# A change to a kernel

A Trainium2 kernel in raw Bass. Each change is traced through the code before it is run; then its result is given, and at the end why.

## The inputs

From the reference program:

~~~python
D_MODEL = 2048
BATCH = 1
SEQ = 256
DEPTH = 1
GRID_W = 64
CTX_LEN = 256
EPS = 1e-6
N_MOD = 6
D_MIX = D_MODEL
D_FOURIER = D_MIX // 2
N_FOURIER_GROUPS = 4
FOURIER_GROUP = D_FOURIER // N_FOURIER_GROUPS
D_SSM = D_MIX - D_FOURIER
SSM_HEAD_DIM = 64
SSM_HEADS = D_SSM // SSM_HEAD_DIM
SSM_GROUPS = 2
SSM_STATE = 128
SSM_CONV = 3
SSM_CHUNK = 128
D_BC = SSM_GROUPS * SSM_STATE
D_XBC = D_SSM + 2 * D_BC
OFF_Z = D_FOURIER
OFF_XBC = OFF_Z + D_SSM
OFF_DT = OFF_XBC + D_XBC
D_IN_PROJ = OFF_DT + 2 * SSM_HEADS
PEER_HEADS = 8
PEER_TOPK = 16
PEER_N_KEYS = 128
PEER_EXPERTS = PEER_N_KEYS * PEER_N_KEYS
PEER_KEY_DIM = 128
PEER_HALF = PEER_KEY_DIM // 2
PEER_TOKEN_BLOCK = 128
kernel_name = 'fourier_ssd_peer_hybrid_dit'
~~~

The reference program's inputs, by name, type and shape:

~~~text
x: float32 [1, 256, 2048]
c: float32 [1, 2048]
ctx: float32 [1, 256, 2048]
c_ctx: float32 [2048]
w_mod: float32 [1, 2048, 12288]
b_mod: float32 [1, 12288]
g_pre_mix: float32 [1, 2048]
g_post_mix: float32 [1, 2048]
g_pre_ffn: float32 [1, 2048]
g_post_ffn: float32 [1, 2048]
w_in: float32 [1, 2048, 3616]
w_fmix: float32 [1, 4, 256, 256]
conv_w: float32 [1, 3, 1536]
conv_b: float32 [1, 1536]
dt_bias_f: float32 [1, 16]
dt_bias_b: float32 [1, 16]
a_log_f: float32 [1, 16]
a_log_b: float32 [1, 16]
d_skip_f: float32 [1, 16]
d_skip_b: float32 [1, 16]
ssm_norm_w: float32 [1, 1024]
w_out: float32 [1, 2048, 2048]
w_query: float32 [1, 2048, 1024]
sub_keys_1: float32 [1, 8, 128, 64]
sub_keys_2: float32 [1, 8, 128, 64]
expert_u: float32 [1, 16384, 2048]
expert_v: float32 [1, 16384, 2048]
~~~

## The kernel

This version passes the check below. Parts that the changes do not touch are left out, as marked.

~~~python
from contextlib import ExitStack
import concourse.bass as bass
from concourse import mybir
F32 = mybir.dt.float32
U32 = mybir.dt.uint32
ALU = mybir.AluOpType
ACT = mybir.ActivationFunctionType
AX = mybir.AxisListType
P = 128
D = 2048
KT = D // P
NQ = 512
EPS = 1e-6
HEADS, HD = 16, 64
OFF_XBC, OFF_DT = 2048, 3584
XBLK, BBLK, NBLK = 8, 10, 12
GROUPS = 4
PH = 8
TOPK = 16
NKEYS = 128
UNITS = 2 * PH
# ... lines 22 to 26 left out
MASKED = -1e30
LOWEST = -3.0e38
C_C, C_CTX, C_BMOD, C_GPM, C_GQM, C_GPF, C_GQF, C_CW, C_CB, C_NW = 0, 16, 32, 128, 144, 160, 176, 192, 228, 240
NCOL = 248
K_ID, K_ONE, K_TU, K_TL, K_MF, K_MB = range(6)
NCST = 6
KIB = 256
RING = ([("scale", n) for n in range(4)]
        + [("in", OFF_XBC + n * NQ) for n in range(3)]
        + [("in", n * NQ) for n in range(4)]
        + [("out", n * NQ) for n in range(4)]
        + [("query", n * NQ) for n in range(2)])
R_XBC, R_FZ, R_OUT, R_QUERY = 4, 7, 11, 15
AHEAD = 4
SHIFTS = 8
SHIFT_AFTER = [3, 2, 3]
# ... lines 43 to 51 stand in the diff
          cols_in, rows_in, cst_in, dft_in, iota_in, out):
    with ExitStack() as ctx:
        arena = ctx.enter_context(nc.sbuf_tensor("arena", [P, 207 * KIB], F32))
        PS = ctx.enter_context(nc.psum_tensor("PS", [P, 8, NQ], F32))
        def sem(name):
            return ctx.enter_context(nc.semaphore(name))
        def at(kib, words):
            assert int(kib * KIB) + words <= 207 * KIB
            return arena[:, int(kib * KIB):int(kib * KIB) + words]
# ... lines 61 to 65 left out
        dt_raw, dt_abs, dt, adt, cum, wst, ecum, dec = [at(72 + 0.5 * i, 128) for i in range(8)]
# ... lines 67 to 71 left out
        AT = at(84, 1024).rearrange("p (b n) -> p b n", b=2)
        catF = at(88, 2048).rearrange("p (k t) -> p k t", k=8)
# ... lines 74 to 80 stand in the diff
        xs = at(136, 4096).rearrange("p (t c) -> p t c", t=4)
        brow = at(152, 1024).rearrange("p (t g n) -> p t g n", t=4, g=2)
        BT = at(156, 1024).rearrange("p (g t) -> p g t", g=2)
# ... lines 84 to 89 left out
        Grow = [at(96, D), at(104, D), at(170, D), at(162, D)]
# ... lines 91 to 99 left out
        cst = at(184, NCST * P).rearrange("p (m n) -> p m n", m=NCST)
        misc = at(187.5, 896)
        temp = at(191, 16 * KIB)
        modrow = [temp[:, 512 * i:512 * i + 512] for i in range(2)]
        s2pad = temp[:, 1032:1544].rearrange("p (k c) -> p k c", c=32)
        convin = [temp[:, 516 * i:516 * i + 516].rearrange("p (s t) -> p s t", s=2) for i in range(2)]
        convmid = [temp[:, 1032 + 512 * i:1544 + 512 * i].rearrange("p (s t) -> p s t", s=2) for i in range(2)]
        convout = [temp[:, 2056 + 512 * i:2568 + 512 * i].rearrange("p (s t) -> p s t", s=2) for i in range(2)]
# ... lines 108 to 114 stand in the diff
        cand, cand_cut = ex[:, 640:896], ex[:, 896:1152]
        used = [0]
        def small(n, space=misc, dtype=F32):
            a = used[0]
            used[0] += n
            assert used[0] <= 896
            return space.bitcast(dtype)[:, a:a + n] if dtype != F32 else space[:, a:a + n]
        cols = small(NCOL)
        s2 = small(2 * KT).rearrange("p (k c) -> p k c", c=2)
# ... lines 124 to 131 stand in the diff
        xsq, fsq, fss = small(2), small(8), small(2)
        warm = small(1)
        nmax = small(2)
        esum = small(2)
        beta = small(2 * AHEAD).rearrange("p (b s) -> p b s", s=2)
        fixed = small(48)
# ... lines 138 to 152 left out
        ident, ones = cst[:, K_ID, :], cst[:, K_ONE, :]
        def dth(v):
            return v.rearrange("p (d t h) -> p d t h", d=2, t=4)
# ... lines 156 to 159 left out
        small_in = sem("small_in")
        row_in = [sem(f"row_in{t}") for t in range(4)]
        mid_in, late_in = sem("mid_in"), sem("late_in")
        keys_in = sem("keys_in")
        ring_in = [sem(f"ring_in{s}") for s in range(2)]
        piece_in = [sem(f"piece_in{i}") for i in range(2)]
        tail_in = [sem(f"tail_in{s}") for s in range(MORE_TAILS)]
        act_order, dve_order, pool_order = sem("act_order"), sem("dve_order"), sem("pool_order")
        s2_ready, ssq_ready, var_ready, std_ready = sem("s2_ready"), sem("ssq_ready"), sem("var_ready"), sem("std_ready")
        xn_ready, xt_ps, ht_evac = sem("xn_ready"), sem("xt_ps"), sem("ht_evac")
        mod_ps, modrow_evac, modT_ps, ht_mod = sem("mod_ps"), sem("modrow_evac"), sem("modT_ps"), sem("ht_mod")
        pads, s2pad_ready = sem("pads"), sem("s2pad_ready")
        shift_in = [sem(f"shift_in{s}") for s in range(3)]
        shf_ready, betapart_ready = sem("shf_ready"), sem("betapart_ready")
        shift_ps, ht_shift, beta_ps, beta_ready = sem("shift_ps"), sem("ht_shift"), sem("beta_ps"), sem("beta_ready")
        xbc_ps, convin_evac, convmid_ready, cv_ready = sem("xbc_ps"), sem("convin_evac"), sem("convmid_ready"), sem("cv_ready")
        tr_ps, row_evac = sem("tr_ps"), sem("row_evac")
        tail_used, col_ps = sem("tail_used"), sem("col_ps")
# ... lines 178 to 190 stand in the diff
            "h2T_ps", "h2T_evac", "q_ps", "q_evac", "keys_zero", "sc_ps", "sc_evac")]
        u_in = [sem(f"u_in{s}") for s in range(NU)]
        v_in = [sem(f"v_in{s}") for s in range(NU)]
        early_in = [sem(f"early_in{s}") for s in range(EARLY)]
        nmax_ready, eexp_ready, idx_ready, gate_ready = sem("nmax_ready"), sem("eexp_ready"), sem("idx_ready"), sem("gate_ready")
        u_used, v_used, coef_ready, pool_go = sem("u_used"), sem("v_used"), sem("coef_ready"), sem("pool_go")
        gelu_ready, esum_ready, coef_done, route_copy, route_step, dve_go = [sem(n) for n in (
            "gelu_ready", "esum_ready", "coef_done", "route_copy", "route_step", "dve_go")]
        tailc_ready, dtpart_ready = sem("tailc_ready"), sem("dtpart_ready")
        acc_ps, fsq_ready, out_ready, out_done = [sem(n) for n in (
            "acc_ps", "fsq_ready", "out_ready", "out_done")]
        block = ctx.enter_context(nc.Block())
        def chain(eng, order):
            count = [0]
            def step(ins):
                count[0] += 1
                ins.then_inc(order, 1)
                eng.wait_ge(order, count[0])
# ... lines 209 to 229 left out
        def _(sp):
            wide = {"in": w_in, "out": w_out, "query": w_query}
            def ring_load(j):
                i = j - 2
                if i >= R_OUT:
                    sp.wait_ge(wo_ps, 2 * (i - R_OUT + 1))
                elif i >= R_FZ:
                    sp.wait_ge(h_ps, 2 * (i - R_FZ + 1))
                elif i == R_XBC:
                    sp.wait_ge(beta_ps, 1)
                elif i > R_XBC:
                    sp.wait_ge(xbc_ps, 4 * (i - R_XBC + 1))
                elif j == R_XBC + 1:
                    sp.wait_ge(shift_ps, SHIFTS)
                elif i >= 0:
                    sp.wait_ge(mod_ps, i + 1)
                name, c0 = RING[j]
                if name == "scale":
                    src = w_mod[4 * P * c0:4 * P * (c0 + 1), D:2 * D].rearrange("(k p) n -> p k n", p=P)
                    for i in range(PIECES):
                        sp.dma_start(wmod_slot[j % 2][:, i:i + 1], src[:, i:i + 1]).then_inc(ring_in[j % 2], 16)
                    return
                src = wide[name].rearrange("(k p) n -> p k n", p=P)[:, :, c0:c0 + NQ]
                for i in range(PIECES):
                    part = slice(i * KT // PIECES, (i + 1) * KT // PIECES)
                    sp.dma_start(wring[j % 2][:, part], src[:, part]).then_inc(piece_in[min(i, 1)] if j == R_XBC else ring_in[j % 2], 16)
            for dst, src in ((cols, cols_in), (cst[:, 0:K_TU], cst_in[:, 0:K_TU]), (rowv, rows_in.to_broadcast([P, 128])), (fixed, iota_in)):
                sp.dma_start(dst, src).then_inc(small_in, 16)
            ring_load(0)
            for t in range(2):
                sp.dma_start(xrow[t], x[t * P:(t + 1) * P, :]).then_inc(row_in[t], 16)
            ring_load(1)
            for t in range(2):
                sp.dma_start(ctxrow[t], ctx_in[t * P:(t + 1) * P, :]).then_inc(row_in[2 + t], 16)
            for j in range(2, R_XBC + 1):
                ring_load(j)
            for i in range(SHIFTS):
                if i >= 3:
                    sp.wait_ge(shift_ps, i - 2)
                elif i:
                    sp.wait_ge(mod_ps, 4)
                else:
                    sp.wait_ge(xt_ps, 16)
                src = w_mod[2 * P * i:2 * P * (i + 1), 0:D].rearrange("(k p) n -> p k n", p=P)
                sp.dma_start(shift_slot[i % 3], src).then_inc(shift_in[i % 3], 16)
            ring_load(R_XBC + 1)
            sp.wait_ge(xn_ready, 2)
            sp.dma_start(dtw, w_in.rearrange("(k p) n -> p k n", p=P)[:, :, OFF_DT:OFF_DT + 32]).then_inc(mid_in, 16)
            sp.dma_start(cst[:, K_TU:], cst_in[:, K_TU:]).then_inc(mid_in, 16)
            for j in range(R_XBC + 2, R_FZ + 1):
# ... lines 280 to 298 stand in the diff
                sp.wait_ge(out_ready, i + 1)
                sp.dma_start(out[t * P:(t + 1) * P, part], xrow[t][:, part]).then_inc(out_done, 16)
            sp.wait_ge(out_done, 2 * PARTS * 16)
        @block.gpsimd
        def _(pool):
# ... lines 304 to 308 left out
            def tail_load(s, half, k, slots=tail_slot):
                src = w_mod[bass.ds(k * P, P), bass.ds(half * 1024 + 4096, 1024)]
                nc.gpsimd.dma_start(slots[s], src).then_inc(tail_in[s], 16)
            pool.wait_ge(shift_ps, SHIFTS)
            for k in range(KT):
                if k >= MORE_TAILS:
                    pool.wait_ge(tail_used, k - MORE_TAILS + 1)
                tail_load(k % MORE_TAILS, 0, k)
            with pool.Fori(1, 4) as half:
                for k in range(KT):
                    pool.wait_ge(tail_used, half * KT + (k - MORE_TAILS + 1))
# ... lines 320 to 353 left out
            for k in range(KT):
                if k >= TAILS:
                    pool.wait_ge(tail_used, 4 * KT + k - TAILS + 1)
                tail_load(k % TAILS, 4, k, tail_late)
            pool.wait_ge(yg_ready, 2)
            pool.wait_ge(y_ps, 2)
            with pool.Fori(5, 8) as half:
                for k in range(KT):
                    pool.wait_ge(tail_used, half * KT + (k - TAILS + 1))
                    pool.sem_inc(pool_go, 1)
                    tail_load(k % TAILS, half, k)
            pool.wait_ge(col_ps, 5)
# ... lines 366 to 370 left out
            pool.wait_ge(col_ps, 8)
            for n in range(2 * TOPK):
                if n % TOPK == 0:
                    pool.wait_ge(idx_ready, n // TOPK + 1)
                if n == EARLY - 1:
                    pool.wait_ge(h2_ready, 2)
# ... lines 377 to 383 stand in the diff
                    if first and u == 0 and j == NU - EARLY:
                        eng.wait_ge(u_used, 2 * TOPK)
# ... lines 386 to 402 left out
        def _(act):
            step = chain(act, act_order)
            A = nc.scalar.activation
            act.wait_ge(small_in, 16 * N_SMALL)
            A(s2[:, :, 0], cols[:, C_C:C_C + KT], ACT.Silu).then_inc(s2_ready, 1)
# ... lines 408 to 454 left out
            def rows_out(b):
                act.wait_ge(tr_ps, b + 1)
                src = PS[:, 2 + b % 2, :].rearrange("p (t c) -> p t c", t=4)
                dst = xs[:, :, b * P:(b + 1) * P] if b < XBLK else brow[:, :, b - XBLK, :]
                A(dst, src, ACT.Copy).then_inc(row_evac, 1)
            for b in range(NBLK + 2):
# ... lines 461 to 466 left out
                if b == DT_AT + 1:
                    act.wait_ge(dt_ps, 1)
                    A(dtpart, PS[:, 7, :], ACT.Copy).then_inc(dtpart_ready, 1)
                    act.wait_ge(dtabs_ready, 1)
                    step(A(dt_abs, dt_abs, ACT.Exp))
                    step(A(rowv[:, 32:64], rowv[:, 32:64], ACT.Exp))
                    A(dt_abs, dt_abs, ACT.Ln, bias=1.0).then_inc(ln_ready, 1)
                if b == DT_AT + 3:
                    act.wait_ge(cum_ps, 1)
                    A(cum, PS[:, 6, 0:128], ACT.Copy).then_inc(cum_ready, 1)
                    act.wait_ge(cum_ready, 1)
                    A(ecum, cum, ACT.Exp).then_inc(dec_ready, 1)
# ... lines 479 to 484 stand in the diff
                    act.wait_ge(tail_used, 4 * KT)
                act.wait_ge(h_ps, j + 1)
                dst = (frow if j < 4 else zrow)[t][:, c * NQ:(c + 1) * NQ]
                A(dst, PS[:, j % 2, :], ACT.Copy if j < 4 else ACT.Silu).then_inc(h_evac, 1)
# ... lines 489 to 494 stand in the diff
            fz_out(0)
            act.wait_ge(st_ps, 1)
            A(SFA.rearrange("p (a b) -> p a b", a=2), PS[:, 6:8, :], ACT.Copy).then_inc(st_used, 1)
# ... lines 498 to 500 left out
            act.wait_ge(st_ps, 3)
            A(SBA.rearrange("p (a b) -> p a b", a=2), PS[:, 6:8, :], ACT.Copy).then_inc(st_used, 1)
# ... lines 503 to 508 stand in the diff
            fz_out(7)
            def pq_out(g):
# ... lines 511 to 513 left out
                A(PQ, PS[:, 0:2, :], ACT.Copy).then_inc(pq_evac, 1)
            def at_out(g):
                act.wait_ge(at_ps, g + 1)
                A(AT, PS[:, 2:4, :], ACT.Copy).then_inc(at_evac, 1)
            def yf_out(g):
                act.wait_ge(yf_ps, g + 1)
                A(catF[:, 2 * g:2 * g + 2, :], PS[:, 4, :].rearrange("p (b t) -> p b t", b=2), ACT.Copy).then_inc(yf_evac, 1)
            def y_squares(c):
                act.wait_ge(yg_ready, c + 1)
                for g in range(2):
                    A(zrow[c][:, g * NQ:(g + 1) * NQ], yssm[c][:, g * NQ:(g + 1) * NQ], ACT.Square,
                      accum_out=gsq[:, 2 * c + g:2 * c + g + 1]).then_inc(gsq_ready, 1)
# ... lines 526 to 534 left out
            def wo_out(n, t):
                act.wait_ge(wo_ps, 2 * n + t + 1)
                ps = PS[:, (n % 2) * 2 + t, :]
# ... lines 538 to 546 stand in the diff
            def x1_norm(t):
                act.wait_ge(x1_ready, t + 1)
# ... lines 549 to 551 left out
            act.wait_ge(yt_ps, 2)
            act.wait_ge(tail_used, 5 * KT)
# ... lines 554 to 561 stand in the diff
            y_norm(1)
            def h2T_out(t):
                for q in range(4):
                    act.wait_ge(h2T_ps, 4 * t + q + 1)
                    A(h2T[t][:, 4 * q:4 * q + 4, :], PS[:, q, :].rearrange("p (k t) -> p k t", k=4),
                      ACT.Copy).then_inc(h2T_evac, 1)
            def scores_out(u):
                act.wait_ge(sc_ps, u + 1)
                if u % PH == 0:
                    act.wait_ge(h2_ready, 2) if u else act.wait_ge(x1_ready, 2)
                A(scores[:, u, :], PS[:, 6 + u % 2, 0:256], ACT.Copy).then_inc(sc_evac, 1)
# ... lines 573 to 576 left out
            for u in range(UNITS):
                t, h = divmod(u, PH)
                act.wait_ge(q_ps, u + 1)
                A(qT[:, h, t * P:(t + 1) * P], PS[:, 4 + u % 2, 0:P], ACT.Copy).then_inc(q_evac, 1)
                if u != 1:
                    scores_out(max(u - 1, 0))
                if u == 0:
# ... lines 584 to 593 stand in the diff
                    if g == 0:
                        eng.wait_ge(gate_ready, u + 1)
                    A(gelu[:, p, GR * g:GR * g + GR], dots[:, p, GR * g:GR * g + GR], ACT.Gelu).then_inc(gelu_ready, 1)
                    eng.wait_ge(gelu_ready, u * (TOPK // GR) + g + 1)
                    for j in range(GR * g, GR * g + GR):
                        A(coef[:, p, j:j + 1], gelu[:, p, j:j + 1], ACT.Copy, scale=gate[:, p, j:j + 1]).then_inc(coef_done, 1)
                    eng.wait_ge(coef_done, u * TOPK + GR * (g + 1))
                    for j in range(GR * g, GR * g + GR):
                        if not (type(u) is int and u * TOPK + j < 8):
                            eng.wait_ge(v_used, u * TOPK + (j - 7))
                        A(diag_slot[j % 8], ident, ACT.Copy, scale=coef[:, p, j:j + 1]).then_inc(coef_ready, 1)
                    if g == 1 and not (type(u) is int and u in (0, UNITS - 1)):
                        softmax_exp(u + 1, 1 - p)
            def after_block(eng, blk):
                if blk:
                    A(warm, ones[:, 0:1], ACT.Sqrt)
                for b in range(4):
                    eng.wait_ge(acc_ps, 3 * blk + b + 1) if b < 3 else eng.wait_ge(v_used, (blk + 1) * PH * TOPK)
# ... lines 612 to 617 left out
        def _(dve):
            step = chain(dve, dve_order)
# ... lines 620 to 625 stand in the diff
            ts(rstd, ssq, 1.0 / D, EPS, ALU.mult, ALU.add).then_inc(var_ready, 1)
            dve.wait_ge(std_ready, 1)
            step(V.reciprocal(rstd, rstd))
            for t in range(4):
                if t >= 2:
                    dve.wait_ge(xt_ps, 4 * (t - 1))
                ts(xn[t % 2], (xrow + ctxrow)[t], rstd[:, t:t + 1], None, ALU.mult).then_inc(xn_ready, 1)
# ... lines 633 to 643 left out
            for k in range(KT):
                for s in range(2):
                    ts(hT[:, s, k, :], hT[:, s, k, :], scl[:, s, k:k + 1], None, ALU.mult).then_inc(ht_mod, 1)
# ... lines 647 to 651 left out
            def tail_tiles(n0, n1):
                for n in range(n0, n1):
                    half, k = divmod(n, KT)
                    slot = n % (MORE_TAILS if half < 4 else TAILS)
                    times = n // MORE_TAILS + 1 if half < 4 else 4 * KT // MORE_TAILS + (n - 4 * KT) // TAILS + 1
                    dve.wait_ge(tail_in[slot], 16 * times)
                    acc, tile = tail_acc[half], (tail_late if half == 4 else tail_slot)[slot]
                    if k == 0:
                        if half in (2, 3, 7):
                            dve.wait_ge(col_ps, {2: 1, 3: 2, 7: 6}[half])
                        if half == 4:
                            dve.wait_ge(st_ps, 6)
                        ins = ts(acc, tile, s2[:, k, 0:1], None, ALU.mult)
                    else:
                        ins = stt(acc, tile, s2[:, k, 0:1], acc, ALU.mult, ALU.add)
                    ins.then_inc(tail_used, 1)
                    dve.wait_ge(tail_used, n + 1)
            def conv(b):
# ... lines 670 to 673 left out
                src, mid = convin[b % 2], convmid[b % 2][:, 0:ns, :]
# ... lines 675 to 680 left out
            for k in range(KT):
                for s in range(2):
                    ts(hT[:, s, k, :], hT[:, s, k, :], shf[:, s, k:k + 1], None, ALU.add).then_inc(ht_shift, 1)
                if k == KT // 2 - 1:
                    dve.wait_ge(beta_ps, 2)
                    V.tensor_copy(beta, PS[:, 6, 0:P].rearrange("p (b s) -> p b s", b=AHEAD)[:, :, 0:2]).then_inc(beta_ready, 1)
            for b in range(NBLK):
                conv(b)
                if b == DT_AT + 1:
# ... lines 690 to 694 left out
                    stt(dt_abs, dt_raw, -1.0, dt_raw, ALU.mult, ALU.min).then_inc(dtabs_ready, 1)
                    dve.wait_ge(ln_ready, 1)
                    step(stt(dt, dt_raw, 0.0, dt_abs, ALU.max, ALU.add))
                    for d in range(2):
                        ea = rowv[:, 32 + 16 * d:48 + 16 * d].unsqueeze(1).to_broadcast([P, 4, HEADS])
                        stt(dth(adt)[:, d], dth(dt)[:, d], -1.0, ea, ALU.mult, ALU.mult).then_inc(adt_ready, 1)
                if b == DT_AT + 3:
                    dve.wait_ge(cum_ready, 1)
                    tt(wst, PS[:, 6, 128:256], cum, ALU.subtract).then_inc(dif_ready, 1)
                    dve.wait_ge(dec_ready, 3)
                    tt(wst, wst, dt, ALU.mult).then_inc(wst_ready, 1)
# ... lines 706 to 722 stand in the diff
                dve.wait_ge(e_ready, i + 1)
                dve.wait_ge(gt_evac, 1)
                e4 = E[d].rearrange("p (g h l) -> p g h l", g=2, h=8)
                for g in range(2):
                    gt = GT[:, g, c, :].unsqueeze(1).to_broadcast([P, 8, P])
                    tt(e4[:, g], e4[:, g], gt, ALU.mult).then_inc(m_ready, 1)
            def st_update(n, new, old):
# ... lines 730 to 733 left out
                tt(n2, n2, PS[:, 6:8, :], ALU.add).then_inc(st_used, 1)
                dve.wait_ge(st_used, n + 1)
            def y_add(c):
                dve.wait_ge(y_ps, c + 1)
                dve.wait_ge(y_init, c + 1)
                y2 = yssm[c].rearrange("p (a b) -> p a b", a=2)
                tt(y2, y2, PS[:, 6:8, :], ALU.add).then_inc(y_used, 1)
                dve.wait_ge(y_used, c + 1)
            def o_add(i):
                c, d = divmod(i, 2)
                dve.wait_ge(o_ps, i + 1)
                tt(heads(R[:, 0:1024]), PS[:, 6:8, :].rearrange("p b (h c) -> p (b h) c", c=HD),
                   per_head(ecum, d, c), ALU.mult).then_inc(o_used, 1)
# ... lines 747 to 750 left out
            def y_gate(c):
                dve.wait_ge(h_evac, 8)
                tt(yssm[c], yssm[c], zrow[c], ALU.mult).then_inc(yg_ready, 1)
                if c:
                    tail_tiles(64, 80)
                dve.wait_ge(gsq_ready, 2 * c + 2)
                rs = grs[:, 2 * c:2 * c + 2]
                ts(rs, gsq[:, 2 * c:2 * c + 2], 1.0 / NQ, EPS, ALU.mult, ALU.add).then_inc(gvar_ready, 1)
                dve.wait_ge(gstd_ready, c + 1)
                step(V.reciprocal(rs, rs))
                for g in range(2):
# ... lines 762 to 774 stand in the diff
            d_make(1)
# ... lines 776 to 785 stand in the diff
            d_make(3)
            m_make(3)
# ... lines 788 to 794 left out
            def yt_out(c):
                dve.wait_ge(yt_ps, c + 1)
                nw = cols[:, C_NW:C_NW + 8].unsqueeze(2).to_broadcast([P, 8, P])
                src = PS[:, 2 + 4 * c:4 + 4 * c, :].rearrange("p b (k t) -> p (b k) t", t=P)
# ... lines 799 to 823 stand in the diff
                dve.wait_ge(wo_evac, 7 + t)
                r = yss[:, t:t + 1]
# ... lines 826 to 832 stand in the diff
            def x1_variance(t):
                dve.wait_ge(xsq_ready, t + 1)
                ts(xsq[:, t:t + 1], xsq[:, t:t + 1], 1.0 / D, EPS, ALU.mult, ALU.add).then_inc(xvar_ready, 1)
            def h2_make(t):
# ... lines 837 to 846 stand in the diff
            def top16(vals, inds, src, cut, go):
                go(V.max(vals[:, 0:8], src))
                go(V.max_index(inds[:, 0:8], vals[:, 0:8], src))
                go(V.match_replace(cut, vals[:, 0:8], src, LOWEST))
                go(V.max(vals[:, 8:16], cut))
                go(V.max_index(inds[:, 8:16], vals[:, 8:16], cut))
# ... lines 853 to 860 left out
            def pick_keys(eng, u, p):
                eng.wait_ge(sc_evac, u + 1 if type(u) is int and u <= 1 else UNITS)
# ... lines 863 to 866 left out
                V.tensor_copy(s_cur.unsqueeze(1), scores[:, u:u + 1, :] if type(u) is int else scores[:, bass.ds(u, 1), :]).then_inc(route_copy, 1)
# ... lines 868 to 920 left out
            def after_block(eng, blk):
                f = fss[:, blk:blk + 1]
                eng.wait_ge(fsq_ready, 4 * (blk + 1))
                step(V.tensor_reduce(f, fsq[:, 4 * blk:4 * blk + 4], AX.X, ALU.add))
# ... lines 925 to 931 stand in the diff
                    tt(xrow[blk][:, part], xrow[blk][:, part], h2row[blk][:, part], ALU.add).then_inc(out_ready, 1)
            pick_keys(dve, 0, 0)
# ... lines 934 to 938 left out
        def _(pe):
            M = nc.tensor.matmul
# ... lines 941 to 1012 left out
            def back_transposes(b):
                pe.wait_ge(cv_ready, b + 1)
                pe.wait_ge(row_evac, b - 1) if b >= 2 else pe.wait_ge(convin_evac, b + 3)
                src = convout[b % 2].rearrange("p s t -> p (s t)") if b < XBLK else BT[:, b - XBLK, :]
# ... lines 1017 to 1026 left out
            for b in range(NBLK + 2):
# ... lines 1028 to 1039 left out
                if b == DT_AT:
                    pe.wait_ge(mid_in, 32)
                    for i in range(4):
                        for j in range(4):
                            k = 4 * i + j
                            ins = M(PS[32 * j:32 * j + 32, 7, :].rearrange("p (s t) -> p s t", s=2), dtw[:, k, :], hT[:, :, k, :],
                                    start=(i == 0), stop=(i == 3), tile_position=(0, 32 * j))
                    ins.then_inc(dt_ps, 1)
                if b == DT_AT + 1:
                    pe.wait_ge(dtpart_ready, 1)
# ... lines 1050 to 1055 stand in the diff
                    M(PS[:, 6, 64:128], cst[:, K_TL, :], adt[:, 64:128], start=True, stop=True)
                    M(PS[:, 6, 128:256], ones, adt, start=True, stop=True).then_inc(cum_ps, 1)
                if b in (7, 9, 11):
                    column_sums((b - 7) // 2)
            def half_chunk(j):
                c, t = divmod(j, 2)
                ring_wait(R_FZ + c)
                pe.wait_ge(h_evac, j - 1) if j >= 2 else pe.wait_ge(convin_evac, NBLK)
                for k in range(KT):
# ... lines 1065 to 1077 stand in the diff
                pe.wait_ge(st_used, n) if n else pe.wait_ge(gt_evac, 1)
                if n == 0:
# ... lines 1080 to 1086 left out
            def y_inside(c):
                pe.wait_ge(w_ready, 6 if c == 0 else 10)
                pe.wait_ge(m_ready, 4 * c + 4)
# ... lines 1090 to 1094 left out
                ins.then_inc(y_ps, 1)
            def y_state(i):
# ... lines 1097 to 1103 left out
                ins.then_inc(o_ps, 1)
            def pq(g):
# ... lines 1106 to 1110 left out
                for b in range(2):
                    for m, k in ((0, 0), (0, 1), (2, 0), (2, 1)):
                        ins = M(PS[:, b, 256 * (m // 2):256 * (m // 2) + 256], dft[:, k, m, b * P:(b + 1) * P],
# ... lines 1114 to 1120 stand in the diff
                        ins = M(PS[:, 2 + b, :].rearrange("p (m n) -> p m n", m=2), frow[k][:, ch:ch + P], dft[:, k, 0:2, :],
                                start=(k == 0), stop=(k == 1))
                ins.then_inc(at_ps, 1)
            def yf_make(g):
                pe.wait_ge(at_evac, g + 1)
# ... lines 1126 to 1128 left out
                for b in range(2):
                    for n, (m, k) in enumerate(((0, 0), (0, 1), (1, 0), (1, 1))):
                        ins = M(PS[:, 4, 256 * b:256 * b + 256], PQ[:, k, 256 * m + P * b:256 * m + P * b + P],
                                AT[:, k, 256 * m:256 * m + 256], start=(n == 0), stop=(n == 3))
                ins.then_inc(yf_ps, 1)
            def y_transposes(c):
                pe.wait_ge(yn_ready, 2 * c + 2)
                pe.wait_ge(at_evac, 4) if c == 0 else pe.wait_ge(y_used, 2)
                for k in range(8):
# ... lines 1138 to 1157 stand in the diff
            half_chunk(3)
            state(3)
# ... lines 1160 to 1169 stand in the diff
            y_state(0)
            at_make(0)
# ... lines 1172 to 1181 left out
            yf_make(2)
            pq(3)
# ... lines 1184 to 1200 stand in the diff
                    ins = M(PS[:, (n % 2) * 2 + t, :], cat[:, k % 8, t * P:(t + 1) * P], wring[(R_OUT + n) % 2][:, k, :],
                            start=(k == 0), stop=(k == KT - 1))
                return ins
            pe.wait_ge(yf_evac, GROUPS)
            for n in range(4):
                ring_wait(R_OUT + n)
# ... lines 1207 to 1212 left out
                for t in range(2):
                    if n >= 2:
# ... lines 1215 to 1225 stand in the diff
                for q in range(4):
                    if t:
                        pe.wait_ge(h2T_evac, q + 1)
                    for i in range(4):
                        k = 4 * q + i
                        ins = nc.tensor.transpose(PS[:, q, i * P:(i + 1) * P], h2row[t][:, k * P:(k + 1) * P], ident)
                    ins.then_inc(h2T_ps, 1)
            def query(u):
# ... lines 1234 to 1241 stand in the diff
                    if h == 0 and k % 4 == 0:
                        pe.wait_ge(h2T_evac, 4 * t + k // 4 + 1)
                    ins = M(PS[:, 4 + u % 2, 0:P], wring[j % 2][:, k, (h % 4) * P:(h % 4 + 1) * P], h2T[t][:, k, :],
                            start=(k == 0), stop=(k == KT - 1))
                ins.then_inc(q_ps, 1)
            def key_scores(u):
                t, h = divmod(u, PH)
# ... lines 1249 to 1254 stand in the diff
            for u in range(UNITS):
                query(u)
                if u == 0:
                    pe.wait_ge(keys_in, 32)
                if u != 1:
# ... lines 1260 to 1273 stand in the diff
                                stop=(type(u) is int and u % PH == PH - 1 and j == TOPK - 1))
                        if type(u) is int and u % PH == PH - 1 and j == TOPK - 1 and b < 3:
# ... lines 1276 to 1281 left out
def _layout(i):
# ... lines 1283 to 1286 left out
    cst = np.stack([np.eye(P), np.ones((P, P)), upper, upper.T, np.where(upper, 0, MASKED),
# ... lines 1288 to 1293 left out
    cols = np.concatenate([_columns(i["c"]), _columns(i["c_ctx"]), _columns(i["b_mod"]), _columns(i["g_pre_mix"]),
# ... lines 1295 to 1317 left out
~~~

## The check

Each version is built for the chip and then run in the instruction-level simulator with its race detector on. The run must end, and the outputs must be finite and agree with the reference within bounds. A version can fail by a data race, a semaphore race, a deadlock, NaN or inf, wrong values, a read of memory that it has not written, or a refusal by the build. The simulator fills memory that was never written with NaN and refuses most reads of bytes that still belong to an earlier tile. The race detector takes semaphore waits and drains, with what follows from them, as order. Queue order serves between TensorE's matmuls and transposes, except in the row-tile case below; on another engine it does not order a compute instruction's write after an earlier compute instruction's read, whatever the distance. It also counts as data races, when nothing orders them, two engines on one PSUM bank and 32-partition quadrant, reads included; two matmuls from different row tiles of one tiling mode into one bank and quadrant; and two Pool instructions in which different Q7 cores both read or both write the same 16 partitions, the cores being counted from each operand's start partition. A wait on an engine's compute instruction covers its earlier compute instructions. Most reads of SBUF or PSUM bytes last written under another tensor's name are refused, padding included.

## Change 1, to the kernel above

~~~diff
--- before.py
+++ after.py
@@ -43,9 +43,10 @@
 PIECES = 4
 DT_AT = AHEAD + 1
 TAIL_QUOTA = [2, 3, 5, 7, 7, 7, 7, 6, 6, 6, 5, 3]
-SPREAD_AT = [(0, 0), (0, 1), (1, 1)]
+ROWS_AT = (1, 1)
 SUMS_AT = {(1, 0): [4, 5], (2, 0): [6], (3, 0): [7]}
 H2T_AT = 4
+LAST_ROWS_AT = 6
 EXP_AT = [2, 10]
 STATES = [(2, 0), (3, 0), (3, 1), (2, 1), (0, 0), (1, 1)]
 def build(nc, x, ctx_in, w_mod, w_in, w_fmix, w_out, w_query, k1t, k2t, expert_u, expert_v,
@@ -74,7 +75,7 @@
         tail_slot = [at(k + 4 * s, 1024) for k in (112, 162) for s in range(TAILS)]
         tail_late = [at(136 + 4 * s, 1024) for s in range(TAILS)]
         tail_acc = [at(k, 1024) for k in (128, 132, 128, 132, 152, 132, 128, 132)]
-        R = at(112, 2048)
+        R = at(112, 1024)
         E = [at(120 + 8 * d, 2048) for d in range(2)]
         ctxrow = [at(136 + 8 * t, D) for t in range(2)]
         xn = [at(162 + 8 * t, D) for t in range(2)]
@@ -108,7 +109,9 @@
         wx = [temp[:, 0:1024], temp[:, 1024:2048]]
         yssm = [temp[:, 2048:3072], at(156, 1024)]
         GT = temp[:, 3080:3592].rearrange("p (g c l) -> p g c l", g=2, c=2)
-        diag_all = temp[:, 0:2048].rearrange("p (k n) -> p k n", k=KT)
+        rowsT, cumT = temp[:, 3840:3968], temp[:, 3968:4096]
+        rows_dram = nc.dram_tensor("tail_rows", (64, P), F32, kind="Internal").ap()
+        cum_dram = nc.dram_tensor("cum_rows", (P, P), F32, kind="Internal").ap()
         ex = at(199, 7 * KIB)
         s_cur, s_cut = ex[:, 0:256], ex[:, 256:384]
         onehot = ex[:, 384:640].rearrange("p (a b) -> p a b", a=TOPK)
@@ -124,8 +127,8 @@
         modc = small(64).rearrange("p (n c) -> p n c", c=2)
         scl = small(2 * KT).rearrange("p (s k) -> p s k", s=2)
         shf = small(2 * KT).rearrange("p (s k) -> p s k", s=2)
-        tailc = small(64).rearrange("p (v k) -> p v k", v=4)
-        rowv = small(128)
+        tails = small(64 + 128)
+        tailc, rowv = tails[:, 0:64].rearrange("p (v k) -> p v k", v=4), tails[:, 64:192]
         ssq, rstd = small(4), small(4)
         gsq, grs = small(4), small(4)
         ysq, yss = small(8), small(2)
@@ -178,13 +181,16 @@
         dt_ps, dtabs_ready, ln_ready, adt_ready, cum_ps = sem("dt_ps"), sem("dtabs_ready"), sem("ln_ready"), sem("adt_ready"), sem("cum_ps")
         cum_ready, dif_ready, dec_ready, wst_ready = sem("cum_ready"), sem("dif_ready"), sem("dec_ready"), sem("wst_ready")
         h_ps, h_evac, gt_ps, gt_evac = sem("h_ps"), sem("h_evac"), sem("gt_ps"), sem("gt_evac")
-        r_ready, b_ps, d_ready, e_ready, m_ready = sem("r_ready"), sem("b_ps"), sem("d_ready"), sem("e_ready"), sem("m_ready")
+        decay_in = [sem(f"decay_in{d}") for d in range(2)]
+        d_ready, e_ready, m_ready = sem("d_ready"), sem("e_ready"), sem("m_ready")
         w_ready, st_ps, st_used, y_ps, y_used, y_init = sem("w_ready"), sem("st_ps"), sem("st_used"), sem("y_ps"), sem("y_used"), sem("y_init")
         o_ps, o_used = sem("o_ps"), sem("o_used")
         pq_ps, pq_evac, at_ps, at_evac, yf_ps, yf_evac = sem("pq_ps"), sem("pq_evac"), sem("at_ps"), sem("at_evac"), sem("yf_ps"), sem("yf_evac")
         yg_ready, gsq_ready, gvar_ready, gstd_ready, yn_ready, yt_ps, yt_evac = [sem(n) for n in (
             "yg_ready", "gsq_ready", "gvar_ready", "gstd_ready", "yn_ready", "yt_ps", "yt_evac")]
-        wo_ps, wo_evac, diag_ready, g_ps, g_evac = sem("wo_ps"), sem("wo_evac"), sem("diag_ready"), sem("g_ps"), sem("g_evac")
+        wo_ps, wo_evac = sem("wo_ps"), sem("wo_evac")
+        vec_ready, rows_ps, rows_evac = sem("vec_ready"), sem("rows_ps"), sem("rows_evac")
+        dram_out, grow_in = sem("dram_out"), sem("grow_in")
         yvar_ready, ystd_ready, x1_ready, xsq_ready, xvar_ready, xstd_ready, h2_ready = [sem(n) for n in (
             "yvar_ready", "ystd_ready", "x1_ready", "xsq_ready", "xvar_ready", "xstd_ready", "h2_ready")]
         h2T_ps, h2T_evac, q_ps, q_evac, keys_zero, sc_ps, sc_evac = [sem(n) for n in (
@@ -280,19 +286,54 @@
                 ring_load(j)
             sp.dma_start(fmix, w_fmix.rearrange("g (b p) n -> p g b n", p=P)).then_inc(late_in, 16)
             sp.dma_start(dft, dft_in).then_inc(late_in, 16)
-            for j in range(R_FZ + 1, R_OUT + 2):
+            def decay_load(i):
+                c, d = divmod(i, 2)
+                r0 = 64 * d + HEADS * c
+                src = cum_dram[r0:r0 + HEADS, :].rearrange("h l -> (h l)").unsqueeze(0).to_broadcast([P, HEADS * P])
+                sp.dma_start(E[d], src).then_inc(decay_in[d], 16)
+            def rows_store(stage, r0, r1):
+                sp.wait_ge(rows_evac, stage)
+                sp.dma_start(rows_dram[r0:r1, :], rowsT[r0:r1, :]).then_inc(dram_out, 16)
+                sp.wait_ge(dram_out, 16 * stage + 16)
+            def grow_load(v):
+                src = rows_dram[KT * v:KT * v + KT, :].rearrange("k p -> (k p)").unsqueeze(0).to_broadcast([P, D])
+                sp.dma_start(Grow[v], src).then_inc(grow_in, 16)
+            sp.wait_ge(cum_ready, 2)
+            sp.dma_start(cum_dram, cumT).then_inc(dram_out, 16)
+            ring_load(R_FZ + 1)
+            sp.wait_ge(dram_out, 16)
+            sp.wait_ge(tail_used, 4 * KT)
+            decay_load(0)
+            sp.wait_ge(col_ps, 4)
+            decay_load(1)
+            ring_load(R_FZ + 2)
+            ring_load(R_FZ + 3)
+            sp.wait_ge(y_ps, 1)
+            decay_load(2)
+            decay_load(3)
+            for j in range(R_OUT, R_OUT + 2):
                 ring_load(j)
+            rows_store(1, 0, 2 * KT)
+            sp.wait_ge(o_ps, 4)
+            grow_load(0)
+            grow_load(1)
             sp.wait_ge(pq_ps, GROUPS)
             sp.wait_ge(yg_ready, 2)
             for t in range(2):
                 sp.dma_start(xrow[t], x[t * P:(t + 1) * P, :]).then_inc(row_in[t], 16)
             for j in range(R_OUT + 2, R_QUERY):
                 ring_load(j)
+            rows_store(2, 2 * KT, 3 * KT)
+            sp.wait_ge(gsq_ready, 4)
+            grow_load(2)
             sp.wait_ge(keys_zero, 1)
             sp.dma_start(keys[0:64, :, 0:NKEYS], k1t).then_inc(keys_in, 16)
             sp.dma_start(keys[64:P, :, NKEYS:2 * NKEYS], k2t).then_inc(keys_in, 16)
             for j in range(R_QUERY, len(RING)):
                 ring_load(j)
+            rows_store(3, 3 * KT, 4 * KT)
+            sp.wait_ge(sc_ps, UNITS)
+            grow_load(3)
             for i in range(2 * PARTS):
                 t, q = divmod(i, PARTS)
                 part = slice(q * D // PARTS, (q + 1) * D // PARTS)
@@ -377,7 +418,7 @@
                 if n >= EARLY:
                     pool.wait_ge(u_used, n - EARLY + 1)
                 gather(expert_u, early[n % EARLY], early_in[n % EARLY], n // TOPK, n % TOPK)
-            pool.wait_ge(g_ps, 4)
+            pool.wait_ge(sc_ps, UNITS)
             def unit(eng, u, p, blk):
                 first, last = type(u) is int and u <= 1, type(u) is int and u == UNITS - 1
                 for j in range(TOPK):
@@ -479,6 +520,9 @@
                     act.wait_ge(dif_ready, 1)
                     A(wst, wst, ACT.Exp).then_inc(dec_ready, 1)
                     A(dec, PS[:, 6, 128:256], ACT.Exp).then_inc(dec_ready, 1)
+                if b == DT_AT + 5:
+                    act.wait_ge(cum_ps, 2)
+                    A(cumT, PS[:, 5, 0:P], ACT.Copy).then_inc(cum_ready, 1)
             def fz_out(j):
                 t, c = j % 2, (j // 2) % 2
                 if j == 0:
@@ -489,6 +533,13 @@
             def decay_exp(i):
                 act.wait_ge(d_ready, i + 1)
                 A(E[i % 2], E[i % 2], ACT.Exp).then_inc(e_ready, 1)
+            def rows_copy(bank):
+                act.wait_ge(rows_ps, {5: 1, 6: 2, 0: 3}[bank])
+                if bank == 6:
+                    act.wait_ge(dram_out, 32)
+                if bank == 0:
+                    act.wait_ge(dram_out, 48)
+                A(rowsT, PS[:, bank, 0:P], ACT.Copy).then_inc(rows_evac, 1)
             act.wait_ge(gt_ps, 1)
             A(GT, PS[:, 6, :].rearrange("p (g c l) -> p g c l", g=2, c=2), ACT.Copy).then_inc(gt_evac, 1)
             decay_exp(0)
@@ -503,6 +554,7 @@
             fz_out(3)
             fz_out(4)
             fz_out(5)
+            rows_copy(5)
             decay_exp(2)
             fz_out(6)
             decay_exp(3)
@@ -538,9 +590,6 @@
                 dst = yrow[t][:, n * NQ:(n + 1) * NQ]
                 step(A(dst, ps, ACT.Square, accum_out=ysq[:, 4 * t + n:4 * t + n + 1]))
                 A(dst, ps, ACT.Copy).then_inc(wo_evac, 1)
-            def g_out(v):
-                act.wait_ge(g_ps, v + 1)
-                A(Grow[v].rearrange("p (a b) -> p a b", a=4), PS[:, 4:8, :], ACT.Copy).then_inc(g_evac, 1)
             def y_norm(t):
                 act.wait_ge(yvar_ready, t + 1)
                 A(yss[:, t:t + 1], yss[:, t:t + 1], ACT.Sqrt).then_inc(ystd_ready, 1)
@@ -554,8 +603,8 @@
             for n in range(4):
                 for t in range(2):
                     wo_out(n, t)
-                    if (n, t) in SPREAD_AT:
-                        g_out(SPREAD_AT.index((n, t)))
+                    if (n, t) == ROWS_AT:
+                        rows_copy(6)
                     if (n, t) == (3, 0):
                         y_norm(0)
                         x1_norm(0)
@@ -584,10 +633,11 @@
                     x1_norm(1)
                 if u == H2T_AT:
                     h2T_out(1)
+                if u == LAST_ROWS_AT:
+                    rows_copy(0)
                 if u in EXP_AT:
                     softmax_exp(EXP_AT.index(u), EXP_AT.index(u))
             scores_out(UNITS - 1)
-            g_out(3)
             def unit(eng, u, p, blk):
                 for g in range(TOPK // GR):
                     eng.wait_ge(u_used, u * TOPK + GR * (g + 1))
@@ -620,6 +670,7 @@
             V = nc.vector
             tt, stt, ts = V.tensor_tensor, V.scalar_tensor_tensor, V.tensor_scalar
             step(V.memset(s2pad, 0.0))
+            step(V.memset(tails[:, 2 * KT:4 * KT], 0.0))
             dve.wait_ge(s2_ready, 2)
             V.tensor_copy(s2pad[:, :, 0:2], s2).then_inc(s2pad_ready, 1)
             dve.wait_ge(ssq_ready, 4)
@@ -706,17 +757,12 @@
                 tail_tiles(sum(TAIL_QUOTA[:b]), sum(TAIL_QUOTA[:b + 1]))
             def h3(a):
                 return a.rearrange("p (h l) -> p h l", h=HEADS)
-            def r_make(i):
-                c, d = divmod(i, 2)
-                a = dth(adt)[:, d, c, :].unsqueeze(2).to_broadcast([P, HEADS, P])
-                tri = cst[:, K_TU + d, :].unsqueeze(1).to_broadcast([P, HEADS, P])
-                tt(h3(R), a, tri, ALU.mult).then_inc(r_ready, 1)
             def d_make(i):
                 c, d = divmod(i, 2)
-                dve.wait_ge(b_ps, i + 1)
+                dve.wait_ge(decay_in[d], 16 * (c + 1))
                 cm = dth(cum)[:, d, c, :].unsqueeze(2).to_broadcast([P, HEADS, P])
                 mask = cst[:, K_MF + d, :].unsqueeze(1).to_broadcast([P, HEADS, P])
-                step(tt(h3(E[d]), PS[:, 2:6, :].rearrange("p b (h l) -> p (b h) l", l=P), cm, ALU.subtract))
+                step(tt(h3(E[d]), h3(E[d]), cm, ALU.subtract))
                 stt(h3(E[d]), h3(E[d]), 0.0, mask, ALU.min, ALU.add).then_inc(d_ready, 1)
             def m_make(i):
                 c, d = divmod(i, 2)
@@ -762,13 +808,13 @@
                     yg = yssm[c][:, g * NQ:(g + 1) * NQ]
                     ts(yg, yg, rs[:, g:g + 1], None, ALU.mult).then_inc(yn_ready, 1)
             dve.wait_ge(mid_in, 32)
-            r_make(0)
             dve.wait_ge(col_ps, 4)
             tt(tailc[:, 0:2, :], PS[:, 7, 256:288].rearrange("p (v k) -> p v k", v=2),
                cols[:, C_BMOD + 32:C_BMOD + 64].rearrange("p (v k) -> p v k", v=2), ALU.add).then_inc(tailc_ready, 1)
             dve.wait_ge(tailc_ready, 1)
+            g1, c1, gf = tailc[:, 0, :], tailc[:, 2, :], tailc[:, 3, :]
+            tt(g1, g1, cols[:, C_GQM:C_GQM + KT], ALU.mult).then_inc(vec_ready, 1)
             d_make(0)
-            r_make(1)
             m_make(0)
             dve.wait_ge(st_used, 1)
             st_update(1, SFB, SFA)
@@ -776,10 +822,8 @@
             m_make(1)
             dve.wait_ge(st_used, 3)
             st_update(3, SBB, SBA)
-            r_make(2)
             y_add(0)
             d_make(2)
-            r_make(3)
             st_update(4, SFA, SFB)
             st_update(5, SBA, SBB)
             m_make(2)
@@ -799,25 +843,14 @@
                 tt(catS[:, :, c * P:(c + 1) * P], src, nw, ALU.mult).then_inc(yt_evac, 1)
             yt_out(0)
             yt_out(1)
-            def diag_make(v, col):
-                if v:
-                    dve.wait_ge(g_ps, v)
-                tt(diag_all, ident.unsqueeze(1).to_broadcast([P, KT, P]), col.unsqueeze(2).to_broadcast([P, KT, P]),
-                   ALU.mult).then_inc(diag_ready, 1)
-            g1, c1, gf = tailc[:, 0, :], tailc[:, 2, :], tailc[:, 3, :]
-            step(tt(g1, g1, cols[:, C_GQM:C_GQM + KT], ALU.mult))
-            diag_make(0, g1)
-            tail_tiles(80, 88)
-            diag_make(1, tailc[:, 1, :])
-            tail_tiles(88, 104)
+            tail_tiles(80, 104)
             dve.wait_ge(col_ps, 6)
             step(tt(c1, PS[:, 4, 0:16], cols[:, C_BMOD + 64:C_BMOD + 80], ALU.add))
-            step(stt(c1, c1, 1.0, cols[:, C_GPF:C_GPF + KT], ALU.add, ALU.mult))
-            diag_make(2, c1)
+            stt(c1, c1, 1.0, cols[:, C_GPF:C_GPF + KT], ALU.add, ALU.mult).then_inc(vec_ready, 1)
             tail_tiles(104, 128)
             dve.wait_ge(col_ps, 8)
             step(tt(gf, PS[:, 4, 16:32], cols[:, C_BMOD + 80:C_BMOD + 96], ALU.add))
-            step(tt(gf, gf, cols[:, C_GQF:C_GQF + KT], ALU.mult))
+            tt(gf, gf, cols[:, C_GQF:C_GQF + KT], ALU.mult).then_inc(vec_ready, 1)
             for t in range(2):
                 dve.wait_ge(row_in[t], 32)
             def x1_make(t):
@@ -826,7 +859,7 @@
                 step(V.tensor_reduce(r, ysq[:, 4 * t:4 * t + 4], AX.X, ALU.add))
                 ts(r, r, 1.0 / D, EPS, ALU.mult, ALU.add).then_inc(yvar_ready, 1)
                 dve.wait_ge(ystd_ready, t + 1)
-                dve.wait_ge(g_evac, 3)
+                dve.wait_ge(grow_in, 32)
                 step(V.reciprocal(r, r))
                 step(stt(yrow[t], yrow[t], r, Grow[0], ALU.mult, ALU.mult))
                 tt(xrow[t], xrow[t], yrow[t], ALU.add).then_inc(x1_ready, 1)
@@ -837,10 +870,11 @@
                 q = xsq[:, t:t + 1]
                 dve.wait_ge(xstd_ready, t + 1)
                 step(V.reciprocal(q, q))
+                dve.wait_ge(grow_in, 48)
                 step(stt(h2row[t], xrow[t], q, Grow[2], ALU.mult, ALU.mult))
+                dve.wait_ge(grow_in, 32)
                 tt(h2row[t], h2row[t], Grow[1], ALU.add).then_inc(h2_ready, 1)
             x1_make(0)
-            diag_make(3, gf)
             x1_variance(0)
             h2_make(0)
             x1_make(1)
@@ -925,7 +959,7 @@
                 ts(f, f, 1.0 / D, EPS, ALU.mult, ALU.add).then_inc(xvar_ready, 1)
                 eng.wait_ge(xstd_ready, blk + 3)
                 step(V.reciprocal(f, f))
-                eng.wait_ge(g_evac, 4)
+                eng.wait_ge(grow_in, 64)
                 for q in range(PARTS):
                     part = slice(q * D // PARTS, (q + 1) * D // PARTS)
                     step(stt(h2row[blk][:, part], PS[:, 4 * blk + q, :], f, Grow[3][:, part], ALU.mult, ALU.mult))
@@ -1050,6 +1084,9 @@
                     for t in range(4):
                         ins = M(PS[:, 6, 32 * t:32 * t + 32], dtpart[:, t * P:(t + 1) * P], sel32, start=True, stop=True)
                     ins.then_inc(dt_ps, 1)
+                if b == DT_AT + 4:
+                    pe.wait_ge(cum_ready, 1)
+                    nc.tensor.transpose(PS[:, 5, 0:P], cum, ident).then_inc(cum_ps, 1)
                 if b == DT_AT + 2:
                     pe.wait_ge(adt_ready, 2)
                     M(PS[:, 6, 0:64], cst[:, K_TU, :], adt[:, 0:64], start=True, stop=True)
@@ -1065,13 +1102,6 @@
                     ins = M(PS[:, j % 2, :], hT[:, 0, k, t * P:(t + 1) * P], wring[(R_FZ + c) % 2][:, k, :],
                             start=(k == 0), stop=(k == KT - 1))
                 ins.then_inc(h_ps, 1)
-            def cum_rows(i):
-                pe.wait_ge(r_ready, i + 1)
-                if i:
-                    pe.wait_ge(d_ready, i)
-                for q in range(4):
-                    ins = M(PS[:, 2 + q, :], ones, R[:, q * NQ:(q + 1) * NQ], start=True, stop=True)
-                ins.then_inc(b_ps, 1)
             def state(n):
                 t, d = STATES[n]
                 pe.wait_ge(w_ready, {0: 1, 1: 2, 2: 3, 3: 4, 4: 7, 5: 8}[n])
@@ -1114,7 +1144,8 @@
                                 fmix[:, g, k, :], start=(k == 0), stop=(k == 1))
                 ins.then_inc(pq_ps, 1)
             def at_make(g):
-                pe.wait_ge(at_evac, g) if g else pe.wait_ge(d_ready, 4)
+                if g:
+                    pe.wait_ge(at_evac, g)
                 for b in range(2):
                     ch = 256 * g + P * b
                     for k in range(2):
@@ -1138,20 +1169,22 @@
                     ins = nc.tensor.transpose(PS[:, 2 + 4 * c + k // 4, (k % 4) * P:(k % 4 + 1) * P],
                                               yssm[c][:, k * P:(k + 1) * P], ident)
                 ins.then_inc(yt_ps, 1)
+            def rows_transpose(stage, bank):
+                pe.wait_ge(vec_ready, stage)
+                nc.tensor.transpose(PS[:, bank, 0:P], tails[:, 0:P], ident).then_inc(rows_ps, 1)
             pe.wait_ge(dec_ready, 3)
             pe.wait_ge(row_evac, BBLK)
             half_chunk(0)
             pe.wait_ge(cv_ready, NBLK)
+            pe.wait_ge(cum_ready, 2)
             for g in range(2):
                 for c in range(2):
                     ins = M(PS[:, 6, (2 * g + c) * P:(2 * g + c + 1) * P], BT[:, g, c * P:(c + 1) * P],
                             CT[:, g, c * P:(c + 1) * P], start=True, stop=True)
             ins.then_inc(gt_ps, 1)
             column_sums(3)
-            cum_rows(0)
             state(0)
             half_chunk(1)
-            cum_rows(1)
             state(1)
             half_chunk(2)
             state(2)
@@ -1160,10 +1193,9 @@
             half_chunk(4)
             y_inside(0)
             half_chunk(5)
-            cum_rows(2)
+            rows_transpose(1, 5)
             state(4)
             half_chunk(6)
-            cum_rows(3)
             state(5)
             half_chunk(7)
             pq(0)
@@ -1184,17 +1216,6 @@
             at_make(3)
             yf_make(3)
             y_transposes(0)
-            def row_spread(v):
-                pe.wait_ge(diag_ready, v + 1)
-                if v:
-                    pe.wait_ge(g_evac, v)
-                if v == 3:
-                    pe.wait_ge(q_evac, UNITS)
-                    pe.wait_ge(sc_evac, UNITS)
-                for q in range(4):
-                    ins = M(PS[:, 4 + q, :].rearrange("p (k n) -> p k n", k=4), ones, diag_all[:, 4 * q:4 * q + 4, :],
-                            start=True, stop=True)
-                ins.then_inc(g_ps, 1)
             def w_out(n, t, k0, k1):
                 for k in range(k0, k1):
                     cat = catF if k < 8 else catS
@@ -1215,11 +1236,12 @@
                         pe.wait_ge(wo_evac, 2 * (n - 2) + t + 1)
                     ins = w_out(n, t, 0 if n else 8, KT)
                     ins.then_inc(wo_ps, 1)
-                    if (n, t) in SPREAD_AT:
-                        row_spread(SPREAD_AT.index((n, t)))
+                    if (n, t) == ROWS_AT:
+                        rows_transpose(2, 6)
                     if (n, t) in SUMS_AT:
                         for half in SUMS_AT[n, t]:
-                            pe.wait_ge(g_evac, 2 if half < 6 else 3)
+                            if half == 6:
+                                pe.wait_ge(vec_ready, 2)
                             column_sums(half, 4, 0)
             def h2_transposes(t):
                 pe.wait_ge(h2_ready, t + 1)
@@ -1234,8 +1256,6 @@
                 t, h = divmod(u, PH)
                 j = R_QUERY + h // 4
                 ring_wait(j)
-                if u == 0:
-                    pe.wait_ge(g_evac, 3)
                 if u >= 2:
                     pe.wait_ge(q_evac, u - 1)
                 for k in range(KT):
@@ -1249,6 +1269,8 @@
                 pe.wait_ge(q_evac, u + 1)
                 if u >= 2:
                     pe.wait_ge(sc_evac, u - 1)
+                if u == 0:
+                    pe.wait_ge(rows_evac, 2)
                 M(PS[:, 6 + u % 2, 0:256], qT[:, h, t * P:(t + 1) * P], keys[:, h, :], start=True, stop=True).then_inc(sc_ps, 1)
             pe.wait_ge(wo_evac, 8)
             h2_transposes(0)
@@ -1260,14 +1282,16 @@
                     key_scores(max(u - 1, 0))
                 if u == H2T_AT:
                     h2_transposes(1)
+                if u == LAST_ROWS_AT:
+                    pe.wait_ge(h2T_evac, 8)
+                    rows_transpose(3, 0)
             key_scores(UNITS - 1)
-            row_spread(3)
             def unit(eng, u, p, blk):
                 for j in range(TOPK):
                     eng.wait_ge(v_in[j % NU], u * (16 * TOPK // NU) + 16 * (j // NU + 1))
                     eng.wait_ge(coef_ready, u * TOPK + j + 1)
-                    if type(u) is int and u == PH and j == 0:
-                        eng.wait_ge(g_evac, 4)
+                    if type(u) is int and u == 0 and j == 0:
+                        eng.wait_ge(rows_evac, 3)
                     for b in range(4):
                         ins = M(PS[:, 4 * blk + b, :], diag_slot[j % 8], vslot[j % NU][:, b * NQ:(b + 1) * NQ],
                                 start=(type(u) is int and u % PH == 0 and j == 0),
~~~

### Trace

1. Hunks in order.
 - Constants: `ROWS_AT`, `LAST_ROWS_AT` replace `SPREAD_AT`.
 - `R` shrinks to 1024 words; `diag_all` goes. `rowsT`, `cumT` appear at temp 3840:4096, with DRAM scratch `tail_rows` and `cum_rows`.
 - `tailc` and `rowv` become halves of `tails`.
 - Semaphores: `r_ready`, `b_ps`, `diag_ready`, `g_ps`, `g_evac` go; `decay_in[2]`, `vec_ready`, `rows_ps`, `rows_evac`, `dram_out`, `grow_in` come.
 - SP: `decay_load` into E, `rows_store`, `grow_load` into Grow.
 - Pool: `g_ps` 4 becomes `sc_ps` UNITS.
 - ACT: cumT copy from bank 5; `rows_copy` from banks 5, 6, 0; `g_out` goes.
 - DVE: memset of tails 32:64; `r_make`, `diag_make` go; `d_make` reads E; `vec_ready` increments; `grow_in` waits.
 - PE: transpose of cum into bank 5, `rows_transpose`, removal of `cum_rows` and `row_spread`, changed waits.

2. Space. `ex` starts at 199 KiB, temp word 2048, and has 7*256 = 1792 words, so it ends at 3840. rowsT is 3840:3968 and cumT 3968:4096, the last word of temp. GT ends at 3592 and convout[1] at 3080. No printed overlap. `R` is read as `R[:, 0:1024]`, which fits. `tails` takes the same 192 words of misc.

3. Decay values. The old path gave sum over k of adt[k,h]*tri[k,l]. The new one transposes cum, whose columns are (d, t, h), so row 64d+16c+h holds that sum over l. `r0 = 64 * d + HEADS * c` picks the 16 rows, flattened to 2048 and broadcast. The values agree.

4. Decay order. Is cumT on DRAM before the reads? ACT raises `cum_ready` to 2 with the copy, SP waits for 2, stores, and waits `dram_out` 16 before `decay_load(0)`. E[0] is 120 to 128 KiB, in the tail slots, released by `tail_used` 64. E[1] is 128 to 136, under the tail accumulators, released by `col_ps` 4. Loads 2 and 3 follow `y_ps` 1, after `y_inside(0)` has read both. Each parity has its own semaphore: 16, then 32, the second load issued only after `d_make` used the first. No mixed increments there.

5. Ring progress. `half_chunk(2)` needs ring R_FZ+1, issued before the decay waits. `column_sums(3)` follows `half_chunk(0)`, so `col_ps` 4 does not depend on later ring loads. R_FZ+2 and R_FZ+3 are issued before `sp.wait_ge(y_ps, 1)`; `y_inside(0)` follows `half_chunk(4)`, which needs R_FZ+2. No cycle.

6. Bank 5 and the removed PE waits. The cum transpose is at b = 9, the copy at b = 10, and PE waits `cum_ready` 2 before GT. `rows_transpose(1, 5)` comes later. `at_make(0)` lost `d_ready` 4, but `cum_rows` no longer uses banks 2 and 3, and `pe.wait_ge(row_evac, BBLK)` precedes the section. This closes on printed lines, the `back_transposes` calls being in left-out code.

7. The tails transposes. The first reads `tails[:, 0:128]`: v = 0, 1 written, v = 2, 3 zeroed by the memset, and rowv 0:64 loaded by DMA and partly overwritten by Exp. Could DVE write c1 while PE still reads? DVE waits `col_ps` 6, raised after the first transpose in PE order. gf is written after `col_ps` 8, whose sum at (3, 0) follows the second transpose at (1, 1). Ordered.

8. Bank 6 and bank 0. Bank 6 was read by `yt_out(1)` on DVE; `vec_ready` 2 comes later on DVE and covers it. `vec_ready` 2 needs `col_ps` 6, given at (1, 0), before (1, 1): no deadlock. `key_scores(0)` waits `rows_evac` 2. Bank 0 waits `h2T_evac` 8, and block 0's accumulation waits `rows_evac` 3. Query 0 writes bank 4 after DVE's gf read, through `h2_ready`. Closed.

9. rowsT reuse. `rows_copy(6)` waits `dram_out` 32 and `rows_copy(0)` 48. SP waits `16 * stage + 16` after each store: 32, 48, 64. One increment group is in flight at a time. Closed.

10. Grow loads. SP issues `grow_load(0)` and `grow_load(1)` after `o_ps` 4, each `.then_inc(grow_in, 16)`. Then come `pq_ps`, `yg_ready`, x loads, ring loads, `rows_store(2, ...)`, `sp.wait_ge(gsq_ready, 4)`, and `grow_load(2)` on the same semaphore. The tenants of 96 to 112 KiB are left out, so nothing is claimed about that release.

11. Question: which increments can satisfy `dve.wait_ge(grow_in, 32)` in `x1_make(0)`? DVE gets there after `wo_evac` 7. The gates of load 2 are `rows_evac` 2, its store, and `gsq_ready` 4, none of which follows this DVE wait. Load 2 can therefore be in flight at the wait. SP never waits on `grow_in` between load 1 and load 2. The Trainium skill (DMA: Bandwidth & Descriptors) says completion is not FIFO per issuing engine and that two DMAs in flight sharing a semaphore can fill each other's count. So 32 can be made of loads 0 and 2, of 1 and 2, or of parts of all three. With 1 and 2, `Grow[0]` is read while load 0 may still be writing.

12. Does another wait rescue it? Load 2's store waits on `dram_out`, which says nothing about loads 0 and 1. `row_in` does not depend on them either. The passing code gives partial waits their own semaphores, as with `piece_in[min(i, 1)]`. In `h2_make` the wait for 48 takes all three loads, so Grow[1] and Grow[2] are covered, and the later 32 is redundant. Load 3 follows `sc_ps` UNITS, hence `h2_ready` 2 and both `h2_make` calls, so 48 and 64 are unambiguous. Only the first 32 is exposed.

13. Remaining. Pool's `sc_ps` UNITS covers PE's last reads of keys and qT. Grow[3] is loaded after the scores and read after `grow_in` 64. Grow[2] at 170 KiB waits `gsq_ready` 4, after the squares.

14. Weighing. Values, banks and progress hold on the printed lines. The fault is the `grow_in` wait for 32 with a third unordered increment group outstanding. The semaphore ambiguity is the root, and the possible early read of Grow[0] follows from it. The forecast is a semaphore race reported at that wait; the residual doubt is that the detector might count same-queue completions as ordered.

Verdict before the run: it fails with a semaphore race (chance of passing: 27 in 100).

### Result

The version passed the check. It also gave the right result on a Trainium2 chip.

## Why change 1 passed

A near version produced NaN or inf:

~~~text
NonfiniteError: PS has 4096 nan elements, 25%
~~~

From that version to this one:

~~~diff
--- before.py
+++ after.py
@@ -671,4 +671,5 @@
             tt, stt, ts = V.tensor_tensor, V.scalar_tensor_tensor, V.tensor_scalar
             step(V.memset(s2pad, 0.0))
+            step(V.memset(tails[:, 2 * KT:4 * KT], 0.0))
             dve.wait_ge(s2_ready, 2)
             V.tensor_copy(s2pad[:, :, 0:2], s2).then_inc(s2pad_ready, 1)
~~~

The near version broke on the output of the first tails transpose. `rows_transpose(1, 5)` sends all of `tails[:, 0:P]` through TensorE when only g1 and the second vector, columns 0:32, are final. Columns 32:48 (`c1`) and 48:64 (`gf`) are computed later, and 64:128 belong to `rowv`, loaded with the small inputs. `step(V.memset(tails[:, 2 * KT:4 * KT], 0.0))` fills exactly columns 32:64, and `pe.wait_ge(vec_ready, stage)` waits on a later VectorE instruction, so the zeros are in place.

Without the memset those 32 columns hold the simulator's NaN fill. They become 32 output rows of 128, which is 4096 of 16384 elements, the 25% in the message. The second transpose would have had only 16 unwritten columns, 12.5%, so the count points to the first.

The rule comes from the check: unwritten memory is NaN, and here a NaN in the rows of PS that `rows_copy(5)` reads stops the run even though `rows_store(1, 0, 2 * KT)` never stores those rows.

`grow_in` is the other close place. Before `grow_load(2)`, `rows_store(2, ...)` executes `sp.wait_ge(dram_out, 16 * stage + 16)`, which, by the DMA page's ordering of semaphore writes, likely covers Grow loads 0 and 1.

The trace in hindsight. Steps 11 and 12 went wrong. Step 12 says the store's wait on `dram_out` "says nothing about loads 0 and 1". The DMA page says each engine's semaphore increment is a strongly ordered write that lands only after every earlier write from that SDMA engine, across its queues. Loads 0 and 1 precede the store on SP and have 128 as their slowest dimension, so k is 16. The store moves 16 rows of 128, so k should also be 16. Its full count, 48, then implies that every engine has landed both loads and their increments before load 2 is issued, so `dve.wait_ge(grow_in, 32)` has one meaning. Step 12 also says that `row_in` does not depend on loads 0 and 1. By the same rule it does: the two x loads are issued on SP after them, are 128 partitions wide, and VectorE waits for `row_in[t]` to reach 32 before `x1_make(0)`. Step 14's forecast rests on these errors. Step 11 used the warnings about non-FIFO completion and shared semaphores, but that first warning concerns a later DMA on fewer engines. Whether the detector reasons this way or simply orders one queue is not shown. Step 7 named the memset correctly but did not say what its absence would cause.

To carry over. When DMAs share a semaphore and the wait is for a partial count, check whether the issuer first waits for the full count of an intervening DMA on the same queue, with that DMA and the earlier ones each on all 16 engines. When a whole tile is transposed before all its columns are computed, check that the unused columns have been written.
